# A change to a kernel

A Trainium2 kernel in Tile. Each change is traced through the code before it is run; then its result is given, and at the end why.

## The inputs

From the reference program:

~~~python
D_MODEL = 1024
BATCH = 1
SEQ = 1024
DEPTH = 1
DEC_BATCH = 8
DEC_SEQ = 4
PAST_LEN = 4096
PAGE_SIZE = 128
ATTN_WIDTH = D_MODEL // 2
HEAD_DIM = 64
N_HEADS = ATTN_WIDTH // HEAD_DIM
N_KV_HEADS = 2
GROUP = N_HEADS // N_KV_HEADS
KV_WIDTH = N_KV_HEADS * HEAD_DIM
WINDOW = 128
POOL_WIDTH = D_MODEL - ATTN_WIDTH
POOL_WINDOWS = (2, 4, 8, 16)
N_POOL_GROUPS = len(POOL_WINDOWS)
POOL_GROUP_WIDTH = POOL_WIDTH // N_POOL_GROUPS
POOL_STATE = max(POOL_WINDOWS) - 1
IN_WIDTH = ATTN_WIDTH + 2 * KV_WIDTH + POOL_WIDTH
MIX_WIDTH = ATTN_WIDTH + POOL_WIDTH
D_FF = ((8 * D_MODEL + 3 * 256 - 1) // (3 * 256)) * 256
PLE_DIM = 256
EPS = 1e-6
kernel_name = "hymba_pool_swa_sink_decoder_step"
_drawn_inputs = setup_inputs
def setup_inputs(seed: int = 0) -> dict:
    key = jax.random.key(seed)
    ks = jax.random.split(key, 24)
    f32 = jnp.float32
    def nrm(k, shape, scale):
        return jax.random.normal(k, shape, f32) * scale
    def gain(k, shape):
        return 1.0 + 0.1 * jax.random.normal(k, shape, f32)
    return {
        "x_prompt": nrm(ks[0], (BATCH, SEQ, D_MODEL), 1.0),
        "x_sample": nrm(ks[1], (DEC_BATCH, DEC_SEQ, D_MODEL), 1.0),
        "p_prompt": nrm(ks[2], (DEPTH, BATCH, SEQ, PLE_DIM), 1.0),
        "p_sample": nrm(ks[3], (DEPTH, DEC_BATCH, DEC_SEQ, PLE_DIM), 1.0),
        "cache_k": nrm(ks[4], (DEPTH, DEC_BATCH, WINDOW, N_KV_HEADS, HEAD_DIM), 1.0),
        "cache_v": nrm(ks[5], (DEPTH, DEC_BATCH, WINDOW, N_KV_HEADS, HEAD_DIM), 1.0),
        "state_pool": nrm(ks[6], (DEPTH, DEC_BATCH, POOL_STATE, POOL_WIDTH), 1.0),
        "norm_mix_pre": gain(ks[7], (DEPTH, D_MODEL)),
        "norm_mix_post": gain(ks[8], (DEPTH, D_MODEL)),
        "norm_ffn_pre": gain(ks[9], (DEPTH, D_MODEL)),
        "norm_ffn_post": gain(ks[10], (DEPTH, D_MODEL)),
        "w_in": nrm(ks[11], (DEPTH, D_MODEL, IN_WIDTH), D_MODEL ** -0.5),
        "w_out": nrm(ks[12], (DEPTH, MIX_WIDTH, D_MODEL), MIX_WIDTH ** -0.5),
        "attn_sinks": nrm(ks[13], (DEPTH, N_HEADS), 0.5),
        "w_pool": nrm(ks[14], (DEPTH, N_POOL_GROUPS, POOL_GROUP_WIDTH, POOL_GROUP_WIDTH), POOL_GROUP_WIDTH ** -0.5),
        "pool_scale": gain(ks[15], (DEPTH, POOL_WIDTH)),
        "w_gate": nrm(ks[16], (DEPTH, D_MODEL, D_FF), D_MODEL ** -0.5),
        "w_up": nrm(ks[17], (DEPTH, D_MODEL, D_FF), D_MODEL ** -0.5),
        "w_down": nrm(ks[18], (DEPTH, D_FF, D_MODEL), D_FF ** -0.5),
        "w_ple": nrm(ks[19], (DEPTH, PLE_DIM, D_MODEL), PLE_DIM ** -0.5),
        "w_ple_gate": nrm(ks[20], (DEPTH, D_MODEL, D_MODEL), D_MODEL ** -0.5),
    }
def setup_inputs(seed=0):
    import zlib
    import numpy as np
    out = dict(_drawn_inputs(seed))
    spreads = {}
    factors = {'attn_sinks': 8.0}
    for name, (base, spread) in spreads.items():
        noise = np.random.default_rng([zlib.crc32(name.encode()), seed]).standard_normal(out[name].shape)
        drawn = base * np.exp(spread * noise) if base else spread * noise
        out[name] = __import__('jax').numpy.asarray(drawn.astype(out[name].dtype))
    for name, factor in factors.items():
        out[name] = (out[name] * factor).astype(out[name].dtype)
    return out
~~~

## The kernel

This version passes the check below. Parts that the changes do not touch are left out, as marked.

~~~python
from contextlib import ExitStack
import numpy as np
import concourse.bass as bass
import concourse.tile as tile
from concourse import mybir
from concourse._compat import with_exitstack
from concourse.masks import make_identity
F32 = mybir.dt.float32
F32R = mybir.dt.float32r
AF = mybir.ActivationFunctionType
ALU = mybir.AluOpType
AX = mybir.AxisListType
P = 128
D = 1024
KC = D // P
SEQ = 1024
NDEC, DSEQ = 8, 4
T = SEQ + NDEC * DSEQ
G = 3
N = T // G
NS = (N,) * G
OFF = tuple(N * g for g in range(G + 1))
NX = N
TB = 3
WIN = 128
NB = SEQ // WIN
PW = (2, 4, 8, 16)
PST = 15
FFC = 22
SLAB = 4
NSLAB = FFC // SLAB
REST = FFC - SLAB * NSLAB
AHEAD = 3
LOOK = 4
PLE = 256
EPS = 1e-6
NEG = -1.0e30
UPRE = 16
UEXT = PST + DSEQ
ULEN = UPRE + SEQ + NDEC * UEXT
W_PAIRS = 4
W_RAW = 3
WARM = 8
A_SLOTS = 30
@with_exitstack
def trunk_kernel(
    ctx: ExitStack,
    tc: tile.TileContext,
    x,
    p,
    w_in,
    w_out_a,
    w_out_b,
    w_pool,
    w_gu,
    w_dn,
    w_dl,
    w_pg,
    w_ple,
    gains,
    pscale,
    sink_p,
    sink_d,
    masks,
    dmask,
    pfix,
    ck,
    cv,
    st,
    y_o,
    kp_o,
    vp_o,
    pp_o,
    ks_o,
    vs_o,
    vn_o,
    ps_o,
):
    nc = tc.nc
    te, ve, se, ge = nc.tensor, nc.vector, nc.scalar, nc.gpsimd
    cpool = ctx.enter_context(tc.tile_pool(name="cpool", bufs=1))
    wpool = ctx.enter_context(tc.tile_pool(name="wpool", bufs=1))
    apool = ctx.enter_context(tc.tile_pool(name="apool", bufs=1))
    spool = ctx.enter_context(tc.tile_pool(name="spool", bufs=2))
    psum = ctx.enter_context(tc.tile_pool(name="psum", bufs=8, space=bass.MemoryType.PSUM))
    dpool = ctx.enter_context(tc.tile_pool(name="dpool", bufs=1, space=bass.MemoryType.DRAM))
    cnt = [0]
    def nm(s):
        cnt[0] += 1
        return f"{s}{cnt[0]}"
    def act_tile(shape, dt=F32, s="a"):
        return apool.tile(shape, dt, tag="a", bufs=A_SLOTS, name=nm(s))
    def half(g, dt=F32, s="h"):
        return act_tile([P, 4, NS[g]], dt, s)
    pinned = [False]
    def mt(out, src):
        ins = te.transpose(out, src, ident)
        if pinned[0]:
            tc.keep_in_program_order(ins)
    def mm(*args, **kw):
        ins = te.matmul(*args, **kw)
        if pinned[0]:
            tc.keep_in_program_order(ins)
    def bank():
        return psum.tile([P, 512], F32, tag="b", name=nm("b"))
    def tmp(n, s="t", dt=F32):
        return spool.tile([P, n], dt, tag="tmp", bufs=6, name=nm(s), padded_shape=[P, NX])
    def const(shape, src=None, s="c", dt=F32):
        t = cpool.tile(shape, dt, name=nm(s))
        if src is not None:
            nc.scalar.dma_start(t, src)
        return t
    gn = const([P, 4, KC], gains)
    psc, skp, skd = const([P, 4]), const([P, 8]), const([P, 2])
    ident = const([P, P])
    make_identity(nc, ident)
    diag = const([P, TB, P])
    lap = TB * P - N
    for i in range(TB - 1):
        ge.tensor_copy(diag[:, i, :], ident)
    ge.memset(diag[:, TB - 1, :], 0.0)
    ge.tensor_copy(diag[:, TB - 1, : P - lap], ident[:, lap:])
    ones = const([P, P])
    ge.memset(ones, 1.0)
    ones_r = const([P, P], dt=F32R)
    ge.tensor_copy(ones_r, ones)
    epst = const([P, 1])
    ge.memset(epst, EPS)
    plan = []
    fixed = [False]
    def fix(ins):
        if fixed[0]:
            tc.keep_in_program_order(ins)
    def split(hi, lo, src):
        fix(se.copy(hi, src))
        fix(ve.tensor_tensor(lo, src, hi.bitcast(F32), op=ALU.subtract))
    raws, pairs = {}, {}
    def w_load(j):
        if j >= len(plan) or j in raws:
            return
        src, shape = plan[j]
        t = wpool.tile(shape, F32, tag="wr", bufs=W_RAW, name=nm("wr"))
        nc.sync.dma_start(t, src)
        raws[j] = t
    def w_tile(shape, s):
        return wpool.tile(shape, F32R, tag="wp", bufs=2 * W_PAIRS, name=nm(s))
    def w_split(j):
        if j >= len(plan) or j in pairs:
            return
        w_load(j)
        shape = plan[j][1]
        hi, lo = w_tile(shape, "wh"), w_tile(shape, "wl")
        split(hi, lo, raws[j])
        pairs[j] = (hi, lo)
    lazy = [False]
    def weights(j, ahead=W_PAIRS - 1):
        for i in range(j, j + (0 if lazy[0] else ahead) + 1):
            w_split(i)
            w_load(i + 1)
        return pairs[j]
    def add_plan(src, shape):
        plan.append((src, shape))
        return len(plan) - 1
    U0 = [add_plan(w_in[6 + c], [P, KC, P]) for c in range(4)]
    WK = add_plan(w_in[0], [P, KC, P])
    WV = add_plan(w_in[1], [P, KC, P])
    WQ = [add_plan(w_in[2 + c], [P, KC, P]) for c in range(4)]
    WOP = [add_plan(w_out_a[1, j], [P, 4, 256]) for j in range(2)]
    WOA, WO = [[], []], [[None] * 4, [None] * 4]
    for j in range(2):
        WOA[0].append(add_plan(w_out_a[0, j], [P, 4, 256]))
        WO[0] += [add_plan(w_out_b[2 * j + i], [P, KC, P]) for i in range(2)]
    WOA[1] = [add_plan(w_out_a[0, j], [P, 4, 256]) for j in range(2)]
    WO[1] += [add_plan(w_out_b[m], [P, KC, P]) for m in range(4)]
    ITEMS = []
    def item(kind, *js):
        ITEMS.append((kind, js))
        return len(ITEMS) - 1
    def direct_item(src, shape=(P, KC, P)):
        return item("direct", add_plan(src, list(shape)))
    def half_item(src):
        return item("half", add_plan(src, [P, KC, P]))
    def small_item(src):
        return item("small", add_plan(src, [P, 2, 256]))
    def seven_items(a1, a2, small=None):
        jg = direct_item(a1)
        more = () if small is None else (small_item(small),)
        ju = half_item(a2)
        return (jg, ju, item("sums", jg, ju), *more)
    STEPS = []
    def step(kind, *args):
        STEPS.append((kind, args))
    def s_one(s, i):
        c = SLAB * s + i
        step("one", s, i, (direct_item(w_gu[c, 0]), direct_item(w_gu[c, 1])))
    def s_pair(s, i):
        c = SLAB * s + i
        step("pair", s, i, seven_items(w_gu[c, 0], w_gu[c, 1]))
    def s_dn_one(s, *ts):
        for t in ts:
            step("dn_one", s, t, direct_item(w_dn[s, t // 2, t % 2]))
    def s_dn_pair(s, j):
        step("dn_pair", s, j, seven_items(w_dn[s, j, 0], w_dn[s, j, 1]))
    def s_dn_rest(*gs):
        step("dn_rest", gs, [direct_item(w_dl[j], (P, REST, 512)) for j in range(2)])
    for s in range(AHEAD):
        for i in range(SLAB):
            s_one(s, i)
            if s:
                s_dn_one(s - 1, i)
    step("spill")
    for s in range(NSLAB):
        for i in range(SLAB):
            s_pair(s, i)
            if s == 0 and i < 2:
                s_dn_one(AHEAD - 1, 2 * i, 2 * i + 1)
                if i == 1:
                    step("spill_sums")
            if s and i in (1, 2):
                s_dn_pair(s - 1, i - 1)
    s_pair(NSLAB, 0)
    s_pair(NSLAB, 1)
    step("reload")
    for j in range(2):
        s_dn_pair(NSLAB - 1, j)
    step("combine")
    for s in range(AHEAD, NSLAB):
        for i in range(SLAB):
            s_one(s, i)
            if s > AHEAD:
                s_dn_one(s - 1, i)
            if (s, i) == (AHEAD, 1):
                s_dn_rest(0, 1)
    for i in range(REST):
        s_one(NSLAB, i)
        s_dn_one(NSLAB - 1, 2 * i, 2 * i + 1)
    for i in range(KC // 2):
        step("ple_pair", i, seven_items(w_pg[2 * i], w_pg[2 * i + 1], w_ple[i]))
        if i == 0:
            s_dn_rest(2)
    LATE = (6, 7, *range(6))
    wp = STEPS[-1][1][1][3]
    for m in LATE:
        if m < 6 and m % 2 == 0:
            wp = small_item(w_ple[m // 2])
        step("ple_one", m, wp, direct_item(w_pg[m]))
    made = {}
    def two_in_one(shape):
        t = w_tile([P, 2, shape[1] * shape[2]], "w2")
        return tuple(t[:, h, :].rearrange("p (a b) -> p a b", a=shape[1]) for h in range(2))
    def need(k, ahead=LOOK):
        for i in range(len(made), min(k + ahead + 1, len(ITEMS))):
            kind, js = ITEMS[i]
            if kind == "direct":
                w_split(js[0])
                made[i] = pairs[js[0]]
            elif kind == "half":
                w_load(js[0])
                hl = two_in_one([P, 4, P])
                split(*hl, raws[js[0]][:, 4:8, :])
                made[i] = hl
            elif kind == "small":
                w_load(js[0])
                hl = two_in_one([P, 2, 256])
                split(*hl, raws[js[0]])
                made[i] = hl
            else:
                made[i] = w_sums(*(raws[ITEMS[j][1][0]] for j in js))
            for kind, js in ITEMS[i + 1 : i + 3]:
                if kind != "sums":
                    w_load(js[0])
        return made[k]
    def gemm(ps, ops, start=True, stop=True):
        last = len(ops) - 1
        for i, (wh, wl, xh, xl) in enumerate(ops):
            mm(ps, wh, xh, start=start and i == 0, stop=False)
            mm(ps, wh, xl, start=False, stop=False)
            mm(ps, wl, xh, start=False, stop=stop and i == last)
    def ops8(w, xs):
        wh, wl = w
        return [
            (wh[:, k, :], wl[:, k, :], xs[k // 4][0][:, k % 4, :], xs[k // 4][1][:, k % 4, :])
            for k in range(KC)
        ]
    def rstd_steps(acc):
        n = acc.shape[1]
        sm = bank()
        for i in range(TB):
            at = min(i * P, n - P)
            mm(sm[:, i : i + 1], acc[:, at : at + P], ones[:, 0:1], start=True, stop=True)
        sd = spool.tile([P, TB], F32, tag="sd", name=nm("sd"))
        fix(se.activation(sd, sm[:, :TB], AF.Sqrt, bias=epst, scale=1.0 / D))
        fix(ve.reciprocal(sd, sd))
        hl = spool.tile([P, 2, TB], F32R, tag="hl", name=nm("hl"))
        fix(ve.tensor_copy(hl[:, 0], sd))
        fix(ve.tensor_tensor(hl[:, 1], sd, hl[:, 0].bitcast(F32), op=ALU.subtract))
        dgs = []
        dg2 = act_tile([P, 2, TB, P], F32R, "dg")
        for h in range(2):
            dg = dg2[:, h]
            fix(
                ve.tensor_tensor(
                    dg, diag, hl[:, h].bitcast(F32).unsqueeze(2).to_broadcast([P, TB, P]), op=ALU.mult
                )
            )
            dgs.append(dg.rearrange("p i k -> p (i k)"))
        yield 6, 14
        ps = bank()
        for h in range(2):
            mm(ps[:, :n], ones_r, dgs[h][:, :n], start=h == 0, stop=h == 1)
        return ps[:, :n]
    def acc_rows():
        t = act_tile([P, 4, NX], s="acc")
        return [t[:, g, : NS[g]] for g in range(G)]
    def sum_halves(sqs, acc, eng=ve):
        a, b = sqs
        fix(eng.tensor_tensor(a, a, b, op=ALU.add))
        fix(eng.tensor_tensor(a[:, 0:2, :], a[:, 0:2, :], a[:, 2:4, :], op=ALU.add))
        fix(eng.tensor_tensor(acc, a[:, 0, :], a[:, 1, :], op=ALU.add))
    def bc4(r):
        return r.unsqueeze(1).to_broadcast([P, 4, r.shape[1]])
    def load(dst, src):
        tc.keep_in_program_order(nc.sync.dma_start(dst, src))
    tc.keep_in_program_order(se.activation(const([P, 1]), epst, AF.Sqrt))
    warm = bank()
    for _ in range(WARM):
        te.matmul(warm[:, :P], ones, ones, start=True, stop=True)
    xr = {}
    def x_load(g, h, n=1):
        xr[g, h] = half(g, s="xr")
        for c in range(0, 4, 4 // n):
            cs = slice(c, c + 4 // n)
            k = slice(4 * h + c, 4 * h + c + 4 // n)
            load(xr[g, h][:, cs, :], x[:, k, OFF[g] : OFF[g + 1]])
    xs, acc1, r1 = [[None] * 2 for _ in range(G)], acc_rows(), [None] * G
    def x_operand(g, h):
        t = xr[g, h]
        hi, lo = half(g, F32R), half(g, F32R)
        for c in range(4):
            gc = gn[:, 0, 4 * h + c : 4 * h + c + 1]
            fix(se.activation(hi[:, c, :], t[:, c, :], AF.Identity, scale=gc))
            fix(
                ve.scalar_tensor_tensor(
                    lo[:, c, :], t[:, c, :], gc, hi[:, c, :].bitcast(F32), op0=ALU.mult, op1=ALU.subtract
                )
            )
        xs[g][h] = hi, lo
    def x_squares(g):
        for h in range(2):
            fix(se.activation(xr[g, h], xr[g, h], AF.Square))
    def x_sums(g):
        sum_halves([xr[g, h] for h in range(2)], acc1[g])
    def u_load(c, h):
        j = U0[c]
        if h == 0:
            shape = plan[j][1]
            raws[j] = act_tile(shape) if c == 3 else wpool.tile(shape, F32, tag="wr", bufs=W_RAW, name=nm("wr"))
        load(raws[j][:, 4 * h : 4 * h + 4, :], plan[j][0][:, 4 * h : 4 * h + 4, :])
    def u_split(c, h):
        j = U0[c]
        if h == 0:
            pairs[j] = w_tile(plan[j][1], "wh"), w_tile(plan[j][1], "wl")
        split(*(t[:, 4 * h : 4 * h + 4, :] for t in pairs[j]), raws[j][:, 4 * h : 4 * h + 4, :])
    u_load(0, 0)
    x_load(0, 0, 2)
    for c in range(1, 4):
        u_load(c, 0)
    x_load(0, 1)
    for c in range(2):
        u_load(c, 1)
    x_load(1, 0)
    for c in range(2, 4):
        u_load(c, 1)
    x_load(1, 1)
    fixed[0] = True
    u_split(0, 0)
    x_operand(0, 0)
    for c in range(1, 4):
        u_split(c, 0)
    x_operand(0, 1)
    for c in range(2):
        u_split(c, 1)
    x_load(2, 0)
    x_operand(1, 0)
    for c in range(2, 4):
        u_split(c, 1)
    x_squares(0)
    x_sums(0)
    x_operand(1, 1)
    x_squares(1)
    x_load(2, 1)
    for dst, src in ((psc, pscale), (skp, sink_p), (skd, sink_d)):
        load(dst, src)
    wpl = wpool.tile([P, 4, P], F32, tag="wr", bufs=W_RAW, name="wpl")
    nc.sync.dma_start(wpl, w_pool)
    mixp, mixa = [None] * G, [None] * G
    def mix_tiles(g):
        return half(g, F32R, "mh"), half(g, F32R, "ml")
    wpl2 = act_tile([P, 2, 4, P], F32R)
    wplh, wpll = wpl2[:, 0], wpl2[:, 1]
    sts = act_tile([P, 8 * NDEC * PST + 4 * 16 + 4 * PST])
    n = 4 * NDEC * PST
    stt, pso = (sts[:, i * n : (i + 1) * n].rearrange("p (c b t) -> p c b t", c=4, t=PST) for i in range(2))
    pfx = sts[:, 2 * n : 2 * n + 64].rearrange("p (c t) -> p c t", c=4)
    ppo = sts[:, 2 * n + 64 :].rearrange("p (c t) -> p c t", c=4)
    nc.scalar.dma_start(pfx, pfix)
    nc.sync.dma_start(stt, st)
    def toks(a, g):
        lo, hi = UPRE + OFF[g], UPRE + min(SEQ, OFF[g + 1])
        parts = [(a[:, lo:hi], slice(0, hi - lo))]
        if hi - lo < NS[g]:
            d = a[:, UPRE + SEQ : ULEN].rearrange("p (b t) -> p b t", t=UEXT)
            parts.append((d[:, :, PST:], slice(hi - lo, NS[g])))
        return parts
    def like(a, v):
        return a.rearrange("p (b t) -> p b t", t=DSEQ) if len(v.shape) == 3 else a
    us, ups = [], {}
    for c in range(4):
        ue = act_tile([P, ULEN])
        ge.memset(ue[:, 0:UPRE], 0.0)
        us.append(ue)
    def u_decode(c):
        return us[c][:, UPRE + SEQ : ULEN].rearrange("p (b t) -> p b t", t=UEXT)
    def u_prod(c, g, h):
        if h == 0:
            ups[c, g] = bank()
        ps = ups[c, g][:, : NS[g]]
        wh, wl = pairs[U0[c]]
        xh, xl = xs[g][h]
        for k in range(4):
            mm(ps, wh[:, 4 * h + k, :], xh[:, k, :], start=h == 0 and k == 0, stop=False)
            mm(ps, wh[:, 4 * h + k, :], xl[:, k, :], start=False, stop=False)
        for k in range(4):
            mm(ps, wl[:, 4 * h + k, :], xh[:, k, :], start=False, stop=h == 1 and k == 3)
    def u_evict(c, g):
        for v, cols in toks(us[c], g):
            fix(ve.tensor_tensor(v, like(ups[c, g][:, cols], v), like(r1[g][:, cols], v), op=ALU.mult))
    def u_norm(steps, g):
        try:
            next(steps)
        except StopIteration as e:
            fix(se.copy(acc1[g], e.value))
            r1[g] = acc1[g]
    pinned[0] = True
    norms = [None] * G
    norms[0] = rstd_steps(acc1[0])
    for h in range(2):
        for c in range(4):
            u_prod(c, 0, h)
    u_prod(0, 1, 0)
    u_norm(norms[0], 0)
    x_sums(1)
    u_prod(1, 1, 0)
    x_operand(2, 0)
    u_norm(norms[0], 0)
    for c in range(4):
        u_evict(c, 0)
        if c >= 2:
            u_prod(c, 1, 0)
    fixed[0] = False
    x_operand(2, 1)
    for c in range(4):
        u_prod(c, 1, 1)
    norms[1] = rstd_steps(acc1[1])
    u_norm(norms[1], 1)
    for h in range(2):
        u_prod(0, 2, h)
    u_norm(norms[1], 1)
    x_squares(2)
    x_sums(2)
    for c in range(4):
        u_evict(c, 1)
        se.copy(u_decode(c)[:, :, 0:PST], stt[:, c])
    split(wplh, wpll, wpl)
    norms[2] = rstd_steps(acc1[2])
    u_norm(norms[2], 2)
    for h in range(2):
        u_prod(1, 2, h)
    u_norm(norms[2], 2)
    u_evict(0, 2)
    u_evict(1, 2)
    for c in (2, 3):
        for h in range(2):
            u_prod(c, 2, h)
        u_evict(c, 2)
    def u_pool(c):
        ue, dec = us[c], u_decode(c)
        ge.tensor_copy(ppo[:, c, :], ue[:, UPRE + SEQ - PST : UPRE + SEQ])
        ge.tensor_copy(pso[:, c], dec[:, :, DSEQ:UEXT])
        s = ue
        two = [act_tile([P, ULEN]) for _ in range(min(2, c + 1))]
        for sh in range(c + 1):
            k = 1 << sh
            s2 = two[sh % 2]
            lo = 2 * k - 1
            ge.tensor_tensor(s2[:, lo:ULEN], s[:, lo:ULEN], s[:, lo - k : ULEN - k], op=ALU.add)
            s = s2
        ge.tensor_tensor(s[:, UPRE : UPRE + 16], s[:, UPRE : UPRE + 16], pfx[:, c, :], op=ALU.mult)
        for g in range(G):
            if mixp[g] is None:
                mixp[g] = mix_tiles(g)
            hi, lo = mixp[g]
            for (sv, cols), (uv, _) in zip(toks(s, g), toks(ue, g)):
                ve.scalar_tensor_tensor(sv, sv, 1.0 / PW[c], uv, op0=ALU.mult, op1=ALU.subtract)
                split(like(hi[:, c, cols], sv), like(lo[:, c, cols], sv), sv)
    def u_mix(c):
        for g in range(G):
            ps = bank()
            hi, lo = mixp[g][0][:, c, :], mixp[g][1][:, c, :]
            gemm(ps[:, : NS[g]], [(wplh[:, c, :], wpll[:, c, :], hi, lo)])
            gc = psc[:, c : c + 1]
            se.activation(hi, ps[:, : NS[g]], AF.Identity, scale=gc)
            ve.scalar_tensor_tensor(lo, ps[:, : NS[g]], gc, hi.bitcast(F32), op0=ALU.mult, op1=ALU.subtract)
    qkv = []
    def project(i, j, g):
        ps = bank()
        gemm(ps[:, : NS[g]], ops8(weights(j), xs[g]))
        ve.tensor_tensor(qkv[i][:, OFF[g] : OFF[g + 1]], ps[:, : NS[g]], r1[g], op=ALU.mult)
    PROJ = [WK, WV, *WQ]
    for i, j in enumerate(PROJ):
        qkv.append(act_tile([P, T]))
        for g in range(G) if j != WQ[-1] else (2, 0):
            project(i, j, g)
        if i < 4:
            u_pool(i)
        if 1 <= i < 5:
            u_mix(i - 1)
    kT, vT, qT = qkv[0], qkv[1], qkv[2:]
    nc.scalar.dma_start(pp_o, ppo)
    nc.scalar.dma_start(ps_o, pso)
    misc = act_tile([P, 6, P])
    qd, am, vdec = misc[:, 0, :], misc[:, 1:5, :], misc[: NDEC * DSEQ, 5, :]
    for c in range(4):
        n = NDEC * DSEQ
        ge.tensor_copy(qd[:, c * n : (c + 1) * n], qT[c][:, SEQ:])
    ys = [[half(g, s="y"), None] for g in range(G)]
    nc.scalar.dma_start(am, masks)
    nskp, nskd = const([P, 8]), const([P, 2])
    ge.tensor_scalar(nskp, skp, -1.0, None, op0=ALU.mult)
    ge.tensor_scalar(nskd, skd, -1.0, None, op0=ALU.mult)
    vtok, vmix = act_tile([P, NB, P]), act_tile([P, NB, P])
    def v_turned():
        for h in range(2):
            ps = bank()
            for i in range(4):
                b = 4 * h + i
                mt(ps[:, i * P : (i + 1) * P], vT[:, b * P : (b + 1) * P])
            v = ps.rearrange("p (b c) -> p b c", c=P)
            se.copy(vtok[:, 4 * h : 4 * h + 4, :], v)
            ge.tensor_copy(vmix[0:64, 4 * h : 4 * h + 4, :], vtok[0:64, 4 * h : 4 * h + 4, :])
        ge.tensor_copy(vmix[64:P, 1:NB, :], vtok[64:P, 0 : NB - 1, :])
        ps = bank()
        mt(ps[: NDEC * DSEQ, :P], vT[:, SEQ:])
        se.copy(vdec, ps[: NDEC * DSEQ, :P])
        nc.scalar.dma_start(kp_o, kT[:, SEQ - WIN : SEQ])
        nc.scalar.dma_start(vp_o, vtok[:, NB - 1, :])
    def put(o, lo_tok, n):
        v = o[:, : 4 * n].rearrange("p (c t) -> p c t", t=n)
        at = lo_tok
        while at < lo_tok + n:
            g = max(i for i in range(G) if OFF[i] <= at)
            m = min(lo_tok + n, OFF[g + 1]) - at
            if mixa[g] is None:
                mixa[g] = mix_tiles(g)
            hi, lo = mixa[g]
            src = v[:, :, at - lo_tok : at - lo_tok + m]
            dst = slice(at - OFF[g], at - OFF[g] + m)
            se.copy(hi[:, :, dst], src)
            ve.tensor_tensor(lo[:, :, dst], src, hi[:, :, dst].bitcast(F32), op=ALU.subtract)
            at += m
    def softmax(*parts):
        scale = 0.125
        held = []
        for t, nh, sk, nsk in parts:
            mx = spool.tile([P, nh], F32, tag="mx", name=nm("mx"))
            fix(ve.tensor_reduce(mx, t, axis=AX.X, op=ALU.max))
            nmx = spool.tile([P, nh], F32, tag="nmx", name=nm("nmx"))
            fix(ve.scalar_tensor_tensor(nmx, mx, -scale, nsk, op0=ALU.mult, op1=ALU.min))
            es = spool.tile([P, nh], F32, tag="es", name=nm("es"))
            fix(ve.tensor_tensor(es, sk, nmx, op=ALU.add))
            held.append((nmx, es))
        sums = []
        for (t, nh, _, _), (nmx, es) in zip(parts, held):
            se.activation(es, es, AF.Exp)
            sm = spool.tile([P, nh], F32, tag="sm", name=nm("sm"))
            for c in range(nh):
                se.activation(
                    t[:, c, :], t[:, c, :], AF.Exp, bias=nmx[:, c : c + 1], scale=scale, accum_out=sm[:, c : c + 1]
                )
            sums.append(sm)
        for (t, nh, _, _), (_, es), sm in zip(parts, held, sums):
            fix(ve.tensor_tensor(sm, sm, es, op=ALU.add))
            fix(ve.reciprocal(sm, sm))
            nk = t.shape[2]
            ge.tensor_tensor(t, t, sm.unsqueeze(2).to_broadcast([P, nh, nk]), op=ALU.mult)
    def m4(i):
        return am[:, i, :].unsqueeze(1).to_broadcast([P, 4, WIN])
    def v4(a):
        return a.rearrange("p (c k) -> p c k", k=WIN)
    def scores(b, now_=True):
        t = act_tile([P, 8, WIN])
        nk = 2 * WIN if b else WIN
        lo = b * WIN + WIN - nk
        at = WIN * 4 // nk
        both = [[bank() for _ in range(4 // at)] for _ in range(2)]
        for c in range(4):
            for kv in range(2):
                rows = slice(64 * kv, 64 * kv + 64)
                i = c % at
                mm(
                    both[kv][c // at][:, i * nk : (i + 1) * nk],
                    qT[c][rows, b * WIN : (b + 1) * WIN],
                    kT[rows, lo : lo + nk],
                    start=True,
                    stop=True,
                )
        for kv in range(2):
            tk = t[:, 4 * kv : 4 * kv + 4, :]
            for i, ps in enumerate(both[kv]):
                tc_ = tk[:, i * at : (i + 1) * at, :]
                v = ps.rearrange("p (c k) -> p c k", k=nk)
                if b:
                    m = am[:, 0, :].unsqueeze(1).to_broadcast([P, at, WIN])
                    se.copy(tc_, v[:, :, :WIN])
                    ve.copy_predicated(tc_, m.bitcast(mybir.dt.int32), v[:, :, WIN:])
                else:
                    ve.tensor_tensor(tc_, v, m4(1), op=ALU.add)
        if now_:
            weigh(t)
        return t
    def weigh(t):
        for kv in range(2):
            hs = slice(4 * kv, 4 * kv + 4)
            softmax((t[:, hs, :], 4, skp[:, hs], nskp[:, hs]))
    def turned(b, t):
        ptc = act_tile([P, 8, WIN])
        ptp = act_tile([P, 8, WIN]) if b else None
        for kv in range(2):
            ps = bank()
            hs = slice(4 * kv, 4 * kv + 4)
            for c in range(4):
                mt(ps[:, c * P : (c + 1) * P], t[:, 4 * kv + c, :])
            fix(ve.tensor_tensor(ptc[:, hs, :], v4(ps), m4(2), op=ALU.mult))
            if b:
                fix(ve.tensor_tensor(ptp[:, hs, :], v4(ps), m4(3), op=ALU.mult))
        return ptc, ptp
    def values(b, parts):
        ptc, ptp = parts
        sides = [(kv, slice(64 * kv, 64 * kv + 64), slice(4 * kv, 4 * kv + 4)) for kv in range(2)]
        if not b:
            o = bank()
            for kv, cols, hs in sides:
                mm(o[cols, :], vtok[:, b, cols], ptc[:, hs, :], start=True, stop=True)
            put(o, 0, WIN)
            return
        q = [slice(0, 64), slice(64, P)]
        os_ = [bank() for _ in range(2)]
        for i, v in enumerate((vmix, vtok)):
            for kv, cols, hs in sides:
                mm(os_[i][cols, :256], v[:, b, cols], ptc[:, hs, q[i]], start=True, stop=False)
        for i in range(2):
            for kv, cols, hs in sides:
                mm(os_[i][cols, :256], vtok[q[i], b - 1, cols], ptp[q[i], hs, q[i]], start=False, stop=True)
        for i in range(2):
            put(os_[i], b * WIN + 64 * i, 64)
    ckt = act_tile([P, NDEC, WIN])
    cvt = act_tile([P, NDEC, P])
    dmt = act_tile([P, NDEC * WIN + NDEC * DSEQ])
    nc.sync.dma_start(ckt, ck)
    nc.sync.dma_start(cvt, cv)
    nc.sync.dma_start(dmt, dmask)
    NK = NDEC * WIN + NDEC * DSEQ
    def dscores():
        ts = [act_tile([P, 1, NK]) for _ in range(2)]
        for lo, n in ((0, 512), (512, 512), (1024, NDEC * DSEQ)):
            for kv in range(2):
                rows = slice(64 * kv, 64 * kv + 64)
                ps = bank()
                if lo < 1024:
                    k = ckt[rows].rearrange("p b w -> p (b w)")[:, lo : lo + n]
                else:
                    k = kT[rows, SEQ:]
                mm(ps[:, :n], qd[rows], k, start=True, stop=True)
                ve.tensor_tensor(ts[kv][:, 0, lo : lo + n], ps[:, :n], dmt[:, lo : lo + n], op=ALU.add)
        softmax(*((ts[kv], 1, skd[:, kv : kv + 1], nskd[:, kv : kv + 1]) for kv in range(2)))
        return ts
    def dturned(t):
        pt = act_tile([P, NDEC + 1, P])
        for lo in (0, 4, 8):
            ps = bank()
            n = min(4, NDEC + 1 - lo)
            if lo < 8:
                for i in range(n):
                    mt(ps[:, i * P : (i + 1) * P], t[:, 0, (lo + i) * P : (lo + i + 1) * P])
                se.copy(pt[:, lo : lo + n, :], ps.rearrange("p (b c) -> p b c", c=P))
            else:
                mt(ps[: NDEC * DSEQ, :P], t[:, 0, 1024:])
                se.copy(pt[: NDEC * DSEQ, 8, :], ps[: NDEC * DSEQ, :P])
        return pt
    def dvalues(pts, o):
        sides = [slice(64 * kv, 64 * kv + 64) for kv in range(2)]
        def own(a, b):
            return a.rearrange("p (h r) -> p h r", h=4)[:, :, DSEQ * b : DSEQ * (b + 1)]
        for pt, cols in zip(pts, sides):
            mm(o[cols, :P], vdec[:, cols], pt[: NDEC * DSEQ, 8, :], start=True, stop=False)
        for b in range(NDEC):
            for pt, cols in zip(pts, sides):
                mm(own(o[cols, :P], b), cvt[:, b, cols], own(pt[:, b, :], b), start=False, stop=b == NDEC - 1)
    def out_pool(m, g):
        wh, wl = weights(WOP[m // 2], 1)
        cols = slice((m % 2) * P, (m % 2 + 1) * P)
        ps = bank()
        hi, lo = mixp[g]
        gemm(ps[:, : NS[g]], [(wh[:, k, cols], wl[:, k, cols], hi[:, k, :], lo[:, k, :]) for k in range(4)])
        se.copy(ys[g][0][:, m, :], ps[:, : NS[g]])
    acc = acc_rows()
    def squares_into(acc_g, src, first, eng=ve):
        if first:
            se.activation(acc_g, src, AF.Square)
        else:
            sq = tmp(src.shape[-1], "sq")
            se.activation(sq, src, AF.Square)
            eng.tensor_tensor(acc_g, acc_g, sq, op=ALU.add)
    def out_attn(m, g):
        wh, wl = weights(WOA[g != 2][m // 2], 1)
        cols = slice((m % 2) * P, (m % 2 + 1) * P)
        ps = bank()
        hi, lo = mixa[g]
        gemm(ps[:, : NS[g]], [(wh[:, k, cols], wl[:, k, cols], hi[:, k, :], lo[:, k, :]) for k in range(4)])
        yv = ys[g][0][:, m, :]
        ve.tensor_tensor(yv, yv, ps[:, : NS[g]], op=ALU.add)
        squares_into(acc[g], yv, m == 0)
        se.activation(yv, yv, AF.Identity, scale=gn[:, 1, m : m + 1])
    def out_proj(m, g):
        w = weights(WO[g != 2][m], int(g == 2 and m < KC - 1))
        ps = bank()
        if ys[g][1] is None:
            ys[g][1] = half(g, s="y")
        gemm(ps[:, : NS[g]], ops8(w, [mixa[g], mixp[g]]))
        se.activation(ys[g][1][:, m - 4, :], ps[:, : NS[g]], AF.Identity, scale=gn[:, 1, m : m + 1])
        squares_into(acc[g], ps[:, : NS[g]], False)
    pool = [(out_pool, m, g) for h in (0, 2) for g in (2, 0, 1) for m in (h, h + 1)]
    fill = pool[:9]
    for i in range(4):
        fill += [(out_attn, i, 2), (out_proj, 4 + i, 2)]
    fill += pool[9:]
    def filler(n):
        for _ in range(n):
            if fill:
                f, *at = fill.pop(0)
                f(*at)
    order = [6, 7, 5, 0, 1, 2, 3, 4]
    v_turned()
    fixed[0] = True
    td = dscores()
    fixed[0] = False
    t = scores(order[0], False)
    project(5, WQ[-1], 1)
    filler(1)
    od = bank()
    pts = [dturned(td[0])]
    filler(1)
    pts.append(dturned(td[1]))
    weigh(t)
    filler(1)
    ahead = scores(order[1])
    dvalues(pts, od)
    put(od, SEQ, NDEC * DSEQ)
    kse = act_tile([P, NDEC, WIN])
    ge.tensor_copy(kse[:, :, : WIN - DSEQ], ckt[:, :, DSEQ:])
    ge.tensor_copy(kse[:, :, WIN - DSEQ :], kT[:, SEQ:].rearrange("p (b t) -> p b t", t=DSEQ))
    nc.scalar.dma_start(ks_o, kse)
    nc.scalar.dma_start(vs_o, cvt[DSEQ:, :, :])
    nc.scalar.dma_start(vn_o, vdec)
    for a, b in zip(order, order[1:] + [None]):
        fixed[0] = lazy[0] = b is None
        t2 = ahead or (None if b is None else scores(b))
        ahead = None
        filler(1)
        parts = turned(a, t)
        if b is None:
            lazy[0] = False
            weights(WOA[1][0], 1)
        filler(1)
        values(a, parts)
        t = t2
    fixed[0] = False
    filler(len(fill))
    x1 = [[None] * 2 for _ in range(G)]
    for g in (2, 0, 1):
        for h in range(2):
            x1[g][h] = half(g, s="x1")
            nc.sync.dma_start(x1[g][h], x[:, 4 * h : 4 * h + 4, OFF[g] : OFF[g + 1]])
    x1d = [[dpool.tile([P, 4, NS[g]], F32, name=nm("x1d")) for _ in range(2)] for g in range(G)]
    fs = [None, None, []]
    now, dve = [0.0], [0.0]
    chains = []
    share = [0.6]
    def turn(n):
        now[0] += n
        for ch in [ch for ch in chains if ch[2]] or list(chains):
            while ch in chains and ch[1] <= now[0]:
                try:
                    load, wait = next(ch[0])
                except StopIteration:
                    chains.remove(ch)
                    break
                dve[0] = max(dve[0], now[0]) + load / share[0]
                ch[1] = dve[0] + wait
    def chain(steps, wait=0, alone=False):
        chains.append([steps, now[0] + wait, alone])
    def finish(ch_list):
        for ch in ch_list:
            for _ in ch[0]:
                pass
            chains.remove(ch)
    def ffn_steps(g):
        r = yield from rstd_steps(acc[g])
        for yh, xh in zip(ys[g], x1[g]):
            ve.tensor_tensor(yh, yh, bc4(r), op=ALU.mult)
            ve.tensor_tensor(xh, xh, yh, op=ALU.add)
            se.activation(yh, xh, AF.Square)
            yield 20, 0
        yield 0, 13
        sum_halves(ys[g], acc[g])
        yield 20, 6
        r = yield from rstd_steps(acc[g])
        for h in range(2):
            nc.sync.dma_start(x1d[g][h], x1[g][h])
            for c in range(4):
                k = 4 * h + c
                ve.scalar_tensor_tensor(
                    ys[g][h][:, c, :], x1[g][h][:, c, :], gn[:, 2, k : k + 1], r, op0=ALU.mult, op1=ALU.mult
                )
            yield 14, 0
            if (g, h) == (1, 0):
                t_sum("T1", f7, ys[0], ys[1], flat(ys))
                yield 20, 0
            else:
                op = f_operand(ys[g][h], g)
                yield 10, 0
                if g == 2:
                    nc.sync.dma_start(fsd[h], ys[g][h])
                    fs[2].append(op)
                else:
                    f7[f"B{h + 1}{g + 1}"] = op
        if g == 1:
            for name in ("T3", "T2", "T4"):
                t_sum(name, f7, ys[0], ys[1], flat(ys))
                yield 20, 0
    def flat(t):
        return t[0][0], t[0][1], t[1][0], t[1][1]
    def f_operand(src, g):
        hi, lo = half(g, F32R, "fh"), half(g, F32R, "fl")
        split(hi, lo, src)
        return hi, lo
    f7 = {}
    fsd = [dpool.tile([P, 4, N], F32, name=nm("fsd")) for _ in range(2)]
    def t_sum(name, b7, c0, c1, to):
        (b11, b21), (b12, b22) = c0, c1
        o11, o21, o12, o22 = to
        out, a, b = {
            "T1": (o11, b12, b11),
            "T3": (o12, b22, b12),
            "T2": (o22, b22, o11),
            "T4": (o21, b21, o22),
        }[name]
        ve.tensor_tensor(out, a, b, op=ALU.subtract)
        b7[name] = f_operand(out, 0)
    pinned[0] = True
    chain(ffn_steps(2), 8, alone=True)
    for m in range(4):
        for g in (0, 1):
            out_attn(m, g)
            turn(12)
    for m in range(4, KC):
        weights(WO[1][m], 0)
    for m in range(4, KC):
        out_proj(m, 0)
        turn(24)
    chain(ffn_steps(0), 19)
    for m in range(4, KC):
        out_proj(m, 1)
        need(0, m - 4)
        turn(24)
    chain(ffn_steps(1), 19)
    finish(chains[:-2])
    share[0] = 0.45
    def w_sums(a1, a2):
        a11, a12, a21, a22 = a1[:, 0:4, :], a1[:, 4:8, :], a2[:, 0:4, :], a2[:, 4:8, :]
        two = []
        for src, steps in (
            (a2, ((a21, a11, a21, ALU.subtract), (a22, a22, a21, ALU.subtract))),
            (a1, ((a11, a11, a22, ALU.add), (a12, a12, a22, ALU.subtract))),
        ):
            for out, a, b, op in steps:
                ge.tensor_tensor(out, a, b, op=op)
            hl = w_tile([P, KC, P], "sh"), w_tile([P, KC, P], "sl")
            split(*hl, src)
            two.append(hl)
        s32, s14 = two
        return {"S2": quarter(s32, 1), "S4": quarter(s14, 1), "S3": quarter(s32, 0), "S1": quarter(s14, 0)}
    def ops4(w, x):
        return [(w[0][:, k, :], w[1][:, k, :], x[0][:, k, :], x[1][:, k, :]) for k in range(4)]
    def quarter(w, h):
        return tuple(t[:, 4 * h : 4 * h + 4, :] for t in w)
    def product(w, x):
        ps = bank()
        gemm(ps[:, :N], ops4(w, x))
        turn(12)
        return ps[:, :N]
    def direct(w, xs2):
        ps = bank()
        gemm(ps[:, :N], ops8(w, xs2))
        turn(24)
        return ps[:, :N]
    def add(out, a, ps):
        ve.tensor_tensor(out, a, ps, op=ALU.add)
    def seven(items, x7, done):
        ig, iu, is_ = items[:3]
        wg = need(ig)
        p1 = tmp(N, "p1")
        se.copy(p1, product(quarter(wg, 0), x7["B11"]))
        c11 = tmp(N, "c11")
        add(c11, p1, product(quarter(wg, 1), x7["B21"]))
        done("C11", c11)
        p4 = product(need(iu), x7["T4"])
        s = need(is_)
        add(p1, p1, product(s["S2"], x7["T2"]))
        u3 = tmp(N, "u3")
        add(u3, p1, product(s["S3"], x7["T3"]))
        c21 = tmp(N, "c21")
        add(c21, u3, p4)
        done("C21", c21)
        p5 = product(s["S1"], x7["T1"])
        add(u3, u3, p5)
        add(p1, p1, p5)
# ... lines 938 to 944 left out
    def hid_put(g, s, i, ht):
        if (g, s) not in hid:
            if s < NSLAB:
                hid[g, s] = half(g, F32R, "hid"), half(g, F32R, "hid")
            else:
                t = half(g, F32R, "hid")
                hid[g, s] = t[:, :REST, :], t[:, REST : 2 * REST, :]
        hi, lo = hid[g, s]
        split(hi[:, i, :], lo[:, i, :], ht)
    def h_operand(name, src):
        t = act_tile([P, 2, 2, N], F32R, "hp")
        split(t[:, 0], t[:, 1], src)
        h7[name] = t[:, 0], t[:, 1]
    def h_sum(name, out, a, b):
        ve.tensor_tensor(out, a, b, op=ALU.subtract)
        h_operand(name, out)
# ... lines 961 to 993 left out
    def do_one(s, i, items):
        if (s, i) == (AHEAD, 0):
            do_reload_sums()
        sl = tmp(N, "sl")
        se.activation(sl, direct(need(items[0]), fs[2]), AF.Silu)
        ve.tensor_tensor(sl, sl, direct(need(items[1]), fs[2]), op=ALU.mult)
        hid_put(2, s, i, sl)
    def o_add(g, m, ps):
        if os_[g] is None:
            os_[g] = [half(g, s="o") for h in range(2)]
        o = os_[g][m // 4][:, m % 4, :]
        if (g, m) not in begun:
            begun.add((g, m))
            se.copy(o, ps)
        else:
            ve.tensor_tensor(o, o, ps, op=ALU.add)
        return o
    begun = set()
    def do_dn_one(s, t, it):
        wh, wl = need(it)
        hi, lo = hid[2, s]
        for r in range(2):
            ps = bank()
            gemm(ps[:, :N], [(wh[:, 2 * c + r, :], wl[:, 2 * c + r, :], hi[:, c, :], lo[:, c, :]) for c in range(SLAB)])
            turn(12)
            o_add(2, 4 * (t % 2) + 2 * (t // 2) + r, ps[:, :N])
# ... lines 1020 to 1022 left out
        for at, which, h, x in (
            (1, ia, 0, "B11"),
            (2, ia, 1, "B21"),
            (4, ib, None, "T4"),
            (6, is_, "S2", "T2"),
            (7, is_, "S3", "T3"),
# ... lines 1029 to 1045 left out
    def do_combine():
        finish(list(chains))
        fixed[0] = False
        for a, b in ((2, 1), (1, 6), (7, 1), (1, 5), (1, 3), (4, 7), (7, 5)):
            ve.tensor_tensor(accp[a], accp[a], accp[b], op=ALU.add)
        os_[0] = [accp[2], accp[4]]
        os_[1] = [accp[1], accp[7]]
        for g in (0, 1):
            begun.update((g, m) for m in range(KC))
    osd = [dpool.tile([P, 4, N], F32, name=nm("osd")) for _ in range(2)]
    def do_spill():
        finish(list(chains))
        share[0] = 0.9
    def do_spill_sums():
        for d, t in zip(osd, os_[2]):
            nc.sync.dma_start(d, t)
    def do_reload():
        fixed[0] = True
        def steps():
            ts = [half(2, s="fr") for h in range(2)]
            for h in range(2):
                nc.sync.dma_start(ts[h], fsd[h])
            yield 0, 75
            for h in range(2):
                fs[2][h] = f_operand(ts[h], 2)
                yield 10, 12
        chain(steps())
    def do_reload_sums():
        os_[2] = [half(2, s="o") for _ in range(2)]
        for d, t in zip(osd, os_[2]):
            nc.sync.dma_start(t, d)
# ... lines 1077 to 1080 left out
    x2d = [[dpool.tile([P, 4, NS[g]], F32, name=nm("x2d")) for _ in range(2)] for g in range(2)]
# ... lines 1082 to 1116 left out
    def pl_load(g):
        pl = half(g, F32R, "pl")
        pls[g] = pl[:, 0:2, :], pl[:, 2:4, :]
        raw = act_tile([P, 2, NS[g]])
        nc.sync.dma_start(raw, p[:, :, OFF[g] : OFF[g + 1]])
        split(*pls[g], raw)
    def pair_operand(g, h, xh):
        nc.sync.dma_start(x2d[g][h], xh)
        if (g, h) != (1, 0):
            x27[f"B{h + 1}{g + 1}"] = f_operand(xh, g)
    def pair_steps():
        for g in (0, 1):
            pl_load(g)
        for g in (0, 1):
            yield from x2_steps(g, pair_operand)
        for name in ("T1", "T2", "T4", "T3"):
            t_sum(name, x27, x2[0], x2[1], flat(os_))
            yield 15, 10
    def one_steps():
        x2s[2] = []
        yield from x2_steps(2, lambda g, h, xh: x2s[2].append(f_operand(xh, g)))
        pl_load(2)
        yield 6, 0
    def embed(wp, xm, m, g, sg):
        wh, wl = need(wp)
        ph, pl = pls[g]
        cols = slice((m % 2) * P, (m % 2 + 1) * P)
        pp = bank()
        gemm(pp[:, :N], [(wh[:, k, cols], wl[:, k, cols], ph[:, k, :], pl[:, k, :]) for k in range(2)])
        turn(6)
        ve.tensor_tensor(sg, sg, pp[:, :N], op=ALU.mult)
        yo = tmp(N, "yo")
        ve.tensor_tensor(yo, sg, xm, op=ALU.add)
        nc.sync.dma_start(y_o[:, m, OFF[g] : OFF[g + 1]], yo)
    xm = [None] * 2
    def do_ple_pair(i, items):
        if i % 2 == 0:
            for g in (0, 1):
                xm[g] = half(g, s="xm")
                nc.sync.dma_start(xm[g], x2d[g][i // 2])
        def done(which, c):
            r, g = (int(a) - 1 for a in which[1:])
            m = 2 * i + r
            se.activation(c, c, AF.Sigmoid)
            embed(items[3], xm[g][:, m % 4, :], m, g, c)
        seven(items, x27, done)
    def do_ple_one(m, wp, w):
        if m == LATE[0]:
            finish(list(chains))
        sg = tmp(N, "sg")
        se.activation(sg, direct(need(w), x2s[2]), AF.Sigmoid)
        embed(wp, x2[2][m // 4][:, m % 4, :], m, 2, sg)
# ... lines 1169 to 1186 left out
_OUTS = [
# ... lines 1188 to 1204 left out
    tiles = lambda w: w.reshape(w.shape[0] // P, P, w.shape[1] // P, P).transpose(2, 1, 0, 3)
# ... lines 1206 to 1240 left out
def kernel(**inputs):
# ... lines 1242 to 1245 left out
    for name, a in _layout(inputs).items():
        arrays[f"in_{name}_dram"] = a
        args.append(nc.dram_tensor(f"in_{name}_dram", a.shape, mybir.dt.from_np(a.dtype), kind="ExternalInput").ap())
    for name, shape in _OUTS:
        args.append(nc.dram_tensor(f"out_{name}_dram", shape, F32, kind="ExternalOutput").ap())
# ... lines 1251 to 1267 left out
~~~

## The check

Each version is built for the chip and then run in the instruction-level simulator with its race detector on. The run must end, and the outputs must be finite and agree with the reference within bounds. A version can fail by a data race, a semaphore race, a deadlock, NaN or inf, wrong values, a read of memory that it has not written, or a refusal by the build. The simulator fills memory that was never written with NaN and refuses most reads of bytes that still belong to an earlier tile. Tile gives a tile its slot at its first write; tiles of one tag take their slots in the order in which the code first writes them, while other ready work may be reordered; a deadlock over slots is found when the kernel is built.

## Change 1, to the kernel above

~~~diff
--- before.py
+++ after.py
@@ -38,10 +38,10 @@
 UPRE = 16
 UEXT = PST + DSEQ
 ULEN = UPRE + SEQ + NDEC * UEXT
-W_PAIRS = 4
+W_PAIRS = 3
 W_RAW = 3
 WARM = 8
-A_SLOTS = 30
+A_SLOTS = 31
 @with_exitstack
 def trunk_kernel(
     ctx: ExitStack,
~~~

### Trace

1. The diff has one hunk with two edits.
 - `W_PAIRS = 4` becomes 3. It sets the slot count of tag "wp" in `wpool` through `bufs=2 * W_PAIRS`, and the default `ahead=W_PAIRS - 1` of `weights`.
 - `A_SLOTS = 30` becomes 31. It sets the slot count of tag "a" in `apool`.
 - No PSUM bank, shape, index or hand-written semaphore is touched.

2. Space. The full-size "wp" tile is `[P, KC, P]` in F32R: 8 × 128 × 4 = 4096 bytes per partition. Going from 8 slots to 6 returns 8192 bytes. The largest "a" tile is `[P, 4, 352]`, 5632 bytes; `[P, ULEN]` with ULEN = 16 + 1024 + 8 × 19 = 1192 takes 4768. One extra slot costs 5632. The sum shrinks by 2560 bytes, so the allocation still fits if it did before.

3. Extra "a" slot. One more slot only delays reuse of the same tag. Every `act_tile` passes `bufs=A_SLOTS`, so the count is consistent. No wait over tag "a" can be added by it.

4. `ahead` in `weights`. The new default is 2, so `project(i, j, g)` splits j, j+1 and j+2: three pairs, six tiles, which equals the new slot count. First calls there are `weights(WK)` with WK = 4, which asks for pairs 4, 5, 6. These need slots of the U0 pairs, so the state of the U0 pairs decides what happens earlier.

5. U0 pairs, first trips. `u_split` has `if h == 0:` then `pairs[j] = w_tile(plan[j][1], "wh"), w_tile(plan[j][1], "wl")`. This does not go through `weights`, so `ahead` does not limit it. Calls in order: `u_split(0, 0)` takes slots 0 and 1 at its first writes; `u_split(1, 0)` takes 2 and 3; `u_split(2, 0)` takes 4 and 5. All six are now held. `u_split(3, 0)` needs a seventh and an eighth. Is one of the six free by then?

6. Who last reads pair 0. `u_prod` does `wh, wl = pairs[U0[c]]` and is called for c = 0 as `u_prod(0, 0, h)`, `u_prod(0, 1, 0)`, `u_prod(0, 1, 1)` and finally `for h in range(2): u_prod(0, 2, h)`. Pair 0 is also still written by `u_split(0, 1)`, which comes after `u_split(3, 0)`. Its slots are released only after all its accessors, thus after `u_prod(0, 2, 1)`. Pair 1 lasts until `u_prod(1, 2, h)`, and pair 2 until `u_prod(2, 2, h)`, both later still.

7. Could the scheduler move `u_prod(0, 2, 1)` ahead of the write of pair 3? Two chains say no.
 - On the Scalar and Vector engines, `fixed[0] = True` stands before `u_split(0, 0)`, and `split` passes both instructions through `fix`, which calls `tc.keep_in_program_order(ins)`. `u_split(3, 0)` therefore precedes `u_split(0, 1)`, `x_operand(0, 1)` and `x_operand(2, 0)` on those engines. Pair 0's second half, `u_split(0, 1)`, is itself an accessor of the tile to be released.
 - On TensorE, `pinned[0] = True` precedes the `u_prod` calls, so every `mm` is kept in order. `u_prod(3, 0, 0)`, which reads pair 3, stands before `u_prod(0, 2, h)`.

8. The cycle closes. The first `se.copy` of `u_split(3, 0)` waits for a "wp" slot. The slot waits for all accessors of pair 0, among them the `se.copy` of `u_split(0, 1)`. That copy is held behind `u_split(3, 0)` on the same engine. Neither can start. The old count of 2 × 4 = 8 matched the four U0 pairs exactly, and 6 does not.

9. Does U0[3] avoid "wp" in some way? `u_load` uses `act_tile(shape) if c == 3`, but that is the raw F32 tile in tag "a"; the split pair for c = 3 still comes from `w_tile`. The exception gives no relief.

10. Remaining places. The item stream with `LOOK = 4` also draws on "wp": `w_sums` makes four tiles, plus direct pairs and `two_in_one` tiles. It would need its own count, with the body of `seven` partly left out. It lies after the stall and cannot matter first.

11. Weighing. Space closes and the extra "a" slot is harmless. The slot wait on the fourth U0 pair is certain on every schedule, because both sides of it are held in program order. It is met in the opening phase, before any output or value can go wrong. The expected failure is a deadlock over "wp" slots, found when the kernel is built.

Verdict before the run: it deadlocks (chance of passing: 2 in 100).

### Result

The version deadlocked.

~~~text
DeadlockException: Deadlock detected!
Tile wpl_204 (needed by I-205, InstDMACopy from kernel.py::395) is waiting for a slot of tag 'wr' of pool 'wpool' (bufs=3); all of that tag's slots are held by wr13_105, wr15_110, wr16_112.
Tile wh29_148 (needed by I-150, InstTensorCopy from kernel.py::135) is waiting for a slot of tag 'wp' of pool 'wpool' (bufs=6); all of that tag's slots are held by wh21_126, wh25_140, wh27_144, wl22_127, wl26_141, wl28_145.
If the tiles on a line above must be live at the same time, raise bufs= for their tag or give some of them another tag.
  line 1251, in kernel: with tile.TileContext(nc) as tc:
~~~

## Trying a fix

Steps 5 to 8 found this fault. The blocked tile wh29_148 of tag 'wp' is the fourth U0 pair's high half, and the six holders wh21_126 to wl28_145 are the first three pairs; wpl_204 on the 'wr' line waits behind them. W_PAIRS = 3 set it off; WO[1] repeats the four-pair demand, and a lower LOOK suits six slots.

~~~diff
--- before.py
+++ after.py
@@ -32,5 +32,5 @@
 REST = FFC - SLAB * NSLAB
 AHEAD = 3
-LOOK = 4
+LOOK = 3
 PLE = 256
 EPS = 1e-6
@@ -145,10 +145,14 @@
     def w_tile(shape, s):
         return wpool.tile(shape, F32R, tag="wp", bufs=2 * W_PAIRS, name=nm(s))
+    def w_pair(j):
+        shape = plan[j][1]
+        if j in (U0[-1], WO[1][-1]):
+            return act_tile(shape, F32R, "wh"), act_tile(shape, F32R, "wl")
+        return w_tile(shape, "wh"), w_tile(shape, "wl")
     def w_split(j):
         if j >= len(plan) or j in pairs:
             return
         w_load(j)
-        shape = plan[j][1]
-        hi, lo = w_tile(shape, "wh"), w_tile(shape, "wl")
+        hi, lo = w_pair(j)
         split(hi, lo, raws[j])
         pairs[j] = (hi, lo)
@@ -360,5 +364,5 @@
         j = U0[c]
         if h == 0:
-            pairs[j] = w_tile(plan[j][1], "wh"), w_tile(plan[j][1], "wl")
+            pairs[j] = w_pair(j)
         split(*(t[:, 4 * h : 4 * h + 4, :] for t in pairs[j]), raws[j][:, 4 * h : 4 * h + 4, :])
     u_load(0, 0)
~~~

Each four-pair phase now keeps three pairs in the six "wp" slots and one in tag "a". The opening then needs about 29 of 31 "a" slots, and the second pair arrives after the g = 2 mix tiles are dead. LOOK = 3 limits splits between reload and combine to what six slots can hold without a later step. The pool sizes stay those of the change. The risk is the left-out body of the dn_pair steps, where fixed splits could still close a cycle. Chance of passing: 72 in 100.

The patched version passed the check.

The patched version passed, so three "wp" pairs plus one pair in tag "a" are enough for this check; it was not run on a chip. The patch cures the deadlock and keeps both pool sizes. It gives up an item of look-ahead and, while a moved pair lives, two "a" slots, one more than the change added. No run tested the `LOOK` hunk or the `WO[1][-1]` entry in `w_pair` alone, and the need for `LOOK = 3` rests partly on the left-out `dn_pair` body.

## Why change 1 failed

A slot comes back only after every access to its tile, and a wait for it can end only if none of those accesses is held behind the waiter. The rule comes from the code and the message. Before the change, `bufs=2 * W_PAIRS` gave 8 slots, two for each of four pairs, so the fourth U0 pair did not have to wait for an earlier one to be released.

On a chip. The build stops while the instructions are being ordered, so no program exists and nothing reaches a chip.

The trace in hindsight. Steps 5 to 8 decided it, and the steps on space, 2 and 3, hold as well. The trace did not mention the "wr" wait, which follows from the same block: the raw tiles still await their second `u_split`. Step 10 left the item stream under 6 slots uncounted; the patched version passed with 6, but with `LOOK = 3`, so the old `LOOK` is not settled. The trace also did not look at `WO[1]`, whose four pairs are each used for g = 0 before any is used for g = 1.

To carry over. When a pool tag's slot count is cut, count the tiles of that tag that the code holds at once, both on paths that bypass the usual look-ahead helper, here `u_split`, and in loops that use a whole set of tiles twice, here `WO[1]`. Then check whether the later access that would free one is held behind the one that waits, by pinned order or by the data it needs.
